# A change to a kernel

A Trainium2 kernel in raw Bass. Each change is traced through the code before it is run; then its result is given, and at the end why.

## The inputs

From the reference program:

~~~python
D_MODEL = 1024
BATCH = 1
SEQ = 512
DEPTH = 1
DEC_BATCH = 8
DEC_SEQ = 8
PAST_LEN = 4096
PAGE_SIZE = 128
MIX_WIDTH = D_MODEL
SGU_WIDTH = MIX_WIDTH // 2
CONV_WIDTH = MIX_WIDTH - SGU_WIDTH
SGU_HEADS = 4
SGU_HEAD_DIM = SGU_WIDTH // SGU_HEADS
CHUNK = 128
CONV_K = 31
MEM_TOKENS = 256
X_HEADS = 4
X_HEAD_DIM = D_MODEL // X_HEADS
FFN_DIM = 4 * D_MODEL
IN_COLS = 2 * SGU_WIDTH + 2 * CONV_WIDTH
EPS = 1e-6
kernel_name = 'hymba_sgu_conformer_macaron_decoder_step'
_drawn_inputs = setup_inputs
def setup_inputs(seed: int = 0) -> dict:
    key = jax.random.key(seed)
    ks = iter(jax.random.split(key, 48))
    def nrm(shape, scale):
        return jax.random.normal(next(ks), shape, jnp.float32) * scale
    def gain(shape):
        return 1.0 + nrm(shape, 0.02)
    L = DEPTH
    d = D_MODEL
    return {
        'x_prompt': nrm((BATCH, SEQ, d), 1.0),
        'x_sample': nrm((DEC_BATCH, DEC_SEQ, d), 1.0),
        'mem_prompt': nrm((BATCH, MEM_TOKENS, d), 1.0),
        'cache_mem_k': nrm((L, DEC_BATCH, MEM_TOKENS, X_HEADS, X_HEAD_DIM), 1.0),
        'cache_mem_v': nrm((L, DEC_BATCH, MEM_TOKENS, X_HEADS, X_HEAD_DIM), 1.0),
        'state_conv': nrm((L, DEC_BATCH, CONV_K - 1, CONV_WIDTH), 0.5),
        'ffn1_g_pre': gain((L, d)),
        'ffn1_w_gate': nrm((L, d, FFN_DIM), d ** -0.5),
        'ffn1_w_up': nrm((L, d, FFN_DIM), d ** -0.5),
        'ffn1_w_down': nrm((L, FFN_DIM, d), FFN_DIM ** -0.5),
        'ffn1_g_post': gain((L, d)),
        'mix_g_pre': gain((L, d)),
        'mix_w_in': nrm((L, d, IN_COLS), d ** -0.5),
        'sgu_ln_g': gain((L, SGU_WIDTH)),
        'sgu_ln_b': nrm((L, SGU_WIDTH), 0.02),
        'sgu_w_s': nrm((L, SGU_HEADS, CHUNK, CHUNK), CHUNK ** -0.5),
        'sgu_b_s': 1.0 + nrm((L, SGU_HEADS, CHUNK), 0.02),
        'conv_w': nrm((L, CONV_K, CONV_WIDTH), CONV_K ** -0.5),
        'conv_b': nrm((L, CONV_WIDTH), 0.02),
        'conv_ln_g': gain((L, CONV_WIDTH)),
        'conv_ln_b': nrm((L, CONV_WIDTH), 0.02),
        'mix_w_out': nrm((L, MIX_WIDTH, d), MIX_WIDTH ** -0.5),
        'mix_g_post': gain((L, d)),
        'mem_g': gain((L, d)),
        'xattn_g_pre': gain((L, d)),
        'xattn_w_q': nrm((L, d, X_HEADS * X_HEAD_DIM), d ** -0.5),
        'xattn_w_k': nrm((L, d, X_HEADS * X_HEAD_DIM), d ** -0.5),
        'xattn_w_v': nrm((L, d, X_HEADS * X_HEAD_DIM), d ** -0.5),
        'xattn_w_o': nrm((L, X_HEADS * X_HEAD_DIM, d), (X_HEADS * X_HEAD_DIM) ** -0.5),
        'xattn_g_post': gain((L, d)),
        'ffn2_g_pre': gain((L, d)),
        'ffn2_w_gate': nrm((L, d, FFN_DIM), d ** -0.5),
        'ffn2_w_up': nrm((L, d, FFN_DIM), d ** -0.5),
        'ffn2_w_down': nrm((L, FFN_DIM, d), FFN_DIM ** -0.5),
        'ffn2_g_post': gain((L, d)),
    }
def setup_inputs(seed=0):
    import zlib
    import numpy as np
    out = dict(_drawn_inputs(seed))
    spreads = {}
    factors = {'ffn1_g_pre': 3.885,
     'ffn1_g_post': 5.909,
     'sgu_ln_g': 8.091,
     'sgu_ln_b': 8.57,
     'sgu_b_s': 4.702,
     'conv_b': 4.197,
     'conv_ln_g': 7.084,
     'conv_ln_b': 8.0,
     'mix_g_post': 4.064,
     'mem_g': 2.911,
     'xattn_g_pre': 4.992,
     'xattn_g_post': 18.973,
     'ffn2_g_pre': 28.985,
     'ffn2_g_post': 47.087}
    for name, (base, spread) in spreads.items():
        noise = np.random.default_rng([zlib.crc32(name.encode()), seed]).standard_normal(out[name].shape)
        drawn = base * np.exp(spread * noise) if base else spread * noise
        out[name] = __import__('jax').numpy.asarray(drawn.astype(out[name].dtype))
    for name, factor in factors.items():
        out[name] = (out[name] * factor).astype(out[name].dtype)
    return out
~~~

## The kernel

This version passes the check below. Parts that the changes do not touch are left out, as marked.

~~~python
from contextlib import ExitStack
import concourse.bass as bass
from concourse import mybir
F32 = mybir.dt.float32
F32R = mybir.dt.float32r
ACT = mybir.ActivationFunctionType
ALU = mybir.AluOpType
AX_X = mybir.AxisListType.X
ds = bass.ds
PARTS = 2
PDT = F32R
PRODUCTS = [(0, 0), (0, 1), (1, 0)]
P = 128
D = 1024
KT = D // P
FFN = 4096
SEQ = 512
NB = 8
DEC = 8
T = SEQ + NB * DEC
HALF = T // 2
FOLD = T // 4
SPANS = FFN // 512
# ... lines 24 to 27 left out
CW = 512
CT = CW // P
# ... lines 30 to 35 left out
KH = KT // 2
# ... lines 37 to 50 left out
GROUPS = make_groups()
NG = len(GROUPS)
LAST_UP = NG - 3
# ... lines 54 to 134 left out
def build(nc, a, out):
# ... lines 136 to 145 left out
    with ctx:
        def sb(name, shape, dt=F32):
            return ctx.enter_context(nc.sbuf_tensor(name, shape, dt))
        def views(name, *tiles):
            size = 0
            found = {}
            for group in tiles:
                used = 0
                with ExitStack() as inner:
                    for n, shape, dt in group:
                        found[n] = inner.enter_context(nc.sbuf_tensor(n, shape, dt))
                        words = 1
                        for s in shape[1:]:
                            words *= s
                        used += words
                size = max(size, used)
            sb(name, [P, size])
            return found
        def sem(name):
            return ctx.enter_context(nc.semaphore(name))
        ident = sb("ident", [P, P])
        ones = sb("ones", [P, P])
        epst = sb("epst", [P, 3])
        gvec = sb("gvec", [P, 84])
        convw = sb("convw", [P, CT, TAPS + 1])
# ... lines 171 to 177 stand in the diff
        mx, sm = small[:, 0:16], small[:, 16:32]
        smx, ssm = small[:, 32:34], small[:, 34:36]
        mss = small[:, 36:38]
        bst, bag = small[:, 40:70], small[:, 70:80]
# ... lines 182 to 184 left out
        rr = views("region_r", [("R", [P, T], F32), ("acc", [P, T], F32)],
                   [("part6", [P, 2, HALF], F32)])
        rw = views("region_w", [("wp", [P, 2, PARTS, KT, P], PDT), ("kT", [P, KT, MEM], F32), ("vtok", [P, MT, D], F32)],
                   [("wu", [P, 7, PARTS, KH, P], PDT), ("q13", [P, 2, KH, P], F32)],
                   [("wp_", [P, 2, PARTS, KT, P], PDT), ("b12", [P, PARTS, KH, HALF], PDT)],
# ... lines 190 to 192 left out
        R, acc, part6 = (rr[k] for k in ("R", "acc", "part6"))
        wp, kT, vtok, wu, q13, b12, memT, v5 = (rw[k] for k in ("wp", "kT", "vtok", "wu", "q13", "b12", "memT", "v5"))
        above = PARTS * KT * T
        ra = views("region_a", [("nb", [P, 7, PARTS, KH, HALF], PDT)], [("n", [P, PARTS, KT, T], PDT)],
# ... lines 197 to 199 left out
                   [("xb", [P, 5 * PARTS * KH * HALF], PDT), ("ffn_x", [P, PARTS, KT, P], PDT)],
                   [("xc", [P, above], PDT), ("q_x", [P, PARTS, KT, P], PDT)],
                   [("a0", [P, above], F32), ("xin", [P, TT, D], F32)],
                   [("a1", [P, above], F32), ("sv", [P, TT, SGW], F32), ("glu", [P, CT, GLU_W], F32)],
# ... lines 204 to 207 left out
        rm = views("region_mid", [("mid", [P, PARTS, KT, T], PDT)], [("ktok", [P, MT, D], F32)],
                   [("mo", [P, PARTS, 7, 2, HALF], PDT), ("turned", [P, 4, HALF], F32)],
                   [("prob", [P, 2, HEADS, MEM], F32), ("k3", [P, MT, D], F32), ("qs", [P, KT, 2, 4 * 40], F32)],
                   [("taps0", [P, NB, DEC, TAPS], F32), ("spare0", [P, 4 * T - TAPS * NB * DEC], F32),
                    ("lng", [P, SGW], F32), ("lnb", [P, SGW], F32), ("straw", [120, 2, CW], F32),
                    ("taps1", [P, NB, DEC, TAPS], F32), ("spare1", [P, 8 * T - 2 * SGW - 2 * CW - TAPS * NB * DEC], F32)])
        rf = views("region_f", [("f", [P, KT, T], F32)],
                   [("ps", [P, MT, 2, HEADS, 4 * 40], F32)],
                   [("wsr", [P, 4, P], F32), ("graw", [84, P], F32), ("cwraw", [TAPS, CW], F32)])
        rt = views("region_t", [("sq", [P, 2, T], F32), ("sil", [P, 2, T], F32)],
# ... lines 218 to 228 left out
        slots = [ctx.enter_context(nc.psum_tensor(f"slot{i}", [P, 2, 512], F32)) for i in range(4)]
        HI0 = {"mix": 0, "att": 8}
        GATE0 = {"ffn1": 0, "glu0": 2, "glu1": 4, "ffn2": 6}
        STAGE = {"ffn1": 0, "ffn2": 1}
# ... lines 233 to 237 left out
        t1, t2, k1, k2 = slice(0, HALF), slice(HALF, T), slice(KH, KT), slice(0, KH)
        B11, B12, B21, B22 = f[:, k1, t1], f[:, k1, t2], f[:, k2, t1], f[:, k2, t2]
# ... lines 240 to 244 left out
        convb, clg, clb = ([gvec[:, CV0 + 4 * i + t:CV0 + 4 * i + t + 1] for t in range(CT)] for i in range(3))
        NORMED = {"ffn1": ra["ffn_x"], "glu0": rw["mix_x"], "q": ra["q_x"], "ffn2": ra["ffn_x"]}
        def weights(J):
            for name, place in NORMED.items():
                i = J - pl.base[name][0]
                if i in (1, 4):
                    return place
# ... lines 252 to 278 left out
        a11_hi, q13_hi, q2_hi, a2_hi, q4_hi = (sem(x) for x in ("a11_hi", "q13_hi", "q2_hi", "a2_hi", "q4_hi"))
        a11_lo, q13_lo, q2_lo, a2_lo, q4_lo = (sem(x) for x in ("a11_lo", "q13_lo", "q2_lo", "a2_lo", "q4_lo"))
        q1_hi, q1_lo = sem("q1_hi"), sem("q1_lo")
        q13_sum, q2_sum, q4_sum = (sem(x) for x in ("q13_sum", "q2_sum", "q4_sum"))
        p1_done, p5_done, p6_done, p2_done, p7_done, p4_done = (sem(f"p{i}_done") for i in (1, 5, 6, 2, 7, 4))
        p1_copied, p6_copied, p7_copied, c22_done = (sem(x) for x in ("p1_copied", "p6_copied", "p7_copied", "c22_done"))
        c21_silu, c11_silu, c22_silu, c12_silu = (sem(x) for x in ("c21_silu", "c11_silu", "c22_silu", "c12_silu"))
        c12_mul, c21_mul, c22_mul = (sem(x) for x in ("c12_mul", "c21_mul", "c22_mul"))
        s75_sum, s6_sum, s4_sum = (sem(x) for x in ("s75_sum", "s6_sum", "s4_sum"))
        mo_hi = {k: sem(f"mo{k}_hi") for k in ("3", "2", "1", "756", "4")}
        mo_lo = {k: sem(f"mo{k}_lo") for k in ("3", "2", "1", "756", "4")}
# ... lines 290 to 296 stand in the diff
        for s, parts in (("pre", ("squared", "recip", "summed", "hi", "ready")),
                         ("post", ("squared", "recip", "added", "scaled", "done"))):
            made = {x: sem(f"{s}_{x}") for x in parts}
# ... lines 300 to 323 left out
        def slot(u):
            return slots[u % 4]
# ... lines 326 to 329 left out
        def aux(name):
            return slot(pl.aux[name][1])
# ... lines 332 to 335 left out
        def sample_out(part, g):
            return mid[:, part, :, SEQ + 32 * g:SEQ + 32 * (g + 1)].rearrange("p (h d) t -> p d h t", d=2)
# ... lines 338 to 341 left out
        def spread_of(name, half):
            return aux(name)[:, 1, 0:HALF] if half else aux(name)[:, 0, FOLD:FOLD + HALF]
        def spread_over(name):
            return flat(aux(name))[:, FOLD:FOLD + 2 * (512 - FOLD)].rearrange("p (a b) -> p a b", a=2)[:, :, 0:HALF]
# ... lines 346 to 350 left out
        def wait_use_freed(eng, u):
            eng.wait_ge(slot_free[u % 4], u // 4 + 1)
# ... lines 353 to 388 left out
        def group_of(s):
            for name in ("ffn1", "ffn2"):
                n = s - pl.base[name][0] // 2 - PLAIN // 2
                if 0 <= n < NG:
                    return name, n
            return None
        def loaded_by(s):
            return 16 * (s // RAW + 1 + sum(group_of(i) is not None and is_kind(group_of(i)[1], "down")
# ... lines 397 to 399 left out
        def group_use(name, n, role):
            return pl.base[name][1] + PLAIN + USES[n][role]
        def group_count(name, n):
            return NG * STAGE[name] + n + 1
        def group_jobs(name, n):
            return pl.base[name][0] + PLAIN + 2 * (n + 1)
        def is_kind(n, kind):
            return 0 <= n < NG and GROUPS[n][0] == kind
        def pair_of(n):
            return 2 * GROUPS[n][1] + GROUPS[n][2]
        def pair_count(name, pair):
            return 2 * SPANS * STAGE[name] + pair + 1
        LAST_PAIR = 2 * SPANS - 1
        def turned_count(name, pair):
            return (LAST_PAIR + 2) * STAGE[name] + pair + 1
        def operand_count(name, k, pair):
            if k == "756" or k in ONE_BY_ONE:
                return (LAST_PAIR + 3) * STAGE[name] + pair + 1 + (ONE_BY_ONE.index(k) if k in ONE_BY_ONE else 0)
            return pair_count(name, pair)
        def rows_added(name):
# ... lines 420 to 427 stand in the diff
            u = group_use(name, n, "y")
            return slot_free[u % 4], u // 4 + 1
        def f_part(n, m, half):
            o = 4 * GROUPS[n][2]
            return f[:, o:o + 4, :].rearrange("p (q m) (h t) -> p m h q t", m=2, h=2)[:, m, half]
        def quarters(tile):
            return tile[:, :, :].rearrange("p e (h t) -> p (e h) t", h=2)
        def mo_place(k, part, pair):
            j = pair % 2
            if k == "756":
                return mo[:, part, 3:6, j]
            return mo[:, part, MO[{"3": P3, "2": P2, "1": P1, "4": P4, "7": P7, "5": P5, "6": P6}[k]], j]
# ... lines 440 to 442 left out
        def sample_window(ct, k):
            return glu[:, ct, GLU_S:GLU_W].rearrange("p (b k) -> p b k", b=NB)[:, :, k:k + DEC]
# ... lines 445 to 458 left out
        def _(sp):
            def load_slab(s, src, down=False):
                if s >= RAW:
# ... lines 462 to 464 left out
                    elif is_kv(before):
# ... lines 466 to 468 left out
                if down:
# ... lines 470 to 478 left out
            def load_ffn(name):
                s0 = pl.base[name][0] // 2
                gate, up = (w2[f"{name}_w_{x}"].rearrange("(t p) c -> p t c", p=P) for x in ("gate", "up"))
                down = w2[f"{name}_w_down"].rearrange("(s j r p) (o c) -> s o p r j c", j=2, r=2, p=P, c=512)
# ... lines 483 to 488 left out
                for n, (kind, span, i, _) in enumerate(GROUPS):
                    if kind == "down":
                        load_slab(group_slab(name, n), down[span, i], True)
                    else:
                        load_slab(group_slab(name, n), hidden(up if kind == "up" else gate, 2 * span + i))
                if name == "ffn1":
                    sp.wait_ge(job_done, group_jobs(name, LAST_UP))
# ... lines 496 to 499 left out
            sp.dma_start(xin[0:NB * DEC, 4], x_s).then_inc(ld_xs, 16)
# ... lines 501 to 516 left out
            sp.dma_start(y_sample.rearrange("b s d -> (b s) d"), ytok[0:NB * DEC, 4]).then_inc(y_stored, 16)
# ... lines 518 to 522 left out
        def _(pool):
# ... lines 524 to 540 left out
            for b in range(NB):
                o = slice(b * DEC, (b + 1) * DEC)
                pool.dma_start(bd[o, :, o], wsT[0:DEC, :, 0:DEC]).then_inc(ld_bd, 16)
            pool.dma_start(bsb[:, :, :], a["sgu_b_s"].partition_broadcast(P).rearrange("p l h i -> p (l h) i")).then_inc(ld_bs, 16)
            def ffn(name):
                def sum_q2(n):
                    s = group_slab(name, n)
                    pool.wait_ge(a11_lo, group_count(name, n))
                    pool.wait_ge(q13_sum, group_count(name, n))
                    nc.gpsimd.tensor_tensor(a11_of(s), a11_of(s), q13[:, 0], ALU.add).then_inc(q2_sum, 1)
                def sum_q4(n):
# ... lines 552 to 575 stand in the diff
                        nc.gpsimd.tensor_scalar(f[:, i], f[:, i], gain["ffn2_g_post"][i], None, ALU.mult).then_inc(y_gained, 1)
            ffn("ffn1")
            wait_aux(pool, "post1")
            nc.gpsimd.memset(glu[:, :, 0:LEFT], 0.0).then_inc(glu_zero, 1)
# ... lines 580 to 583 left out
            pool.dma_start(cs_s[0, :, 0:LEFT - DEC, :], a["state_conv"][0, :, DEC:LEFT, :]).then_inc(stored, 16)
            pool.wait_ge(sv_b, TT)
            pool.dma_start(cv_p[0, 0, :, :], sv[:, 3]).then_inc(stored, 16)
            pool.dma_start(cv_s.rearrange("l b s c -> (l b s) c"), sv[0:NB * DEC, 4]).then_inc(stored, 16)
# ... lines 588 to 592 left out
            pool.dma_start(cs_p[0, 0, :, :], osm[64:64 + LEFT, :]).then_inc(stored, 16)
            pool.dma_start(cs_s[0, :, LEFT - DEC:LEFT, :], osm[0:NB * DEC, :]).then_inc(stored, 16)
# ... lines 595 to 597 left out
            for b in (1, 2, 3, 0, 4, 5, 6, 7):
# ... lines 599 to 602 left out
                elif b < 4:
# ... lines 604 to 608 left out
            for b in (0, 1, 5, 2, 3, 4):
                if b < 3:
                    wait_aux(pool, f"ktb{4 + b}")
                elif b == 5:
# ... lines 613 to 620 left out
        def _(act):
            def prepare(J, products=None):
# ... lines 623 to 628 left out
                elif last_user(J) is not None:
# ... lines 630 to 695 left out
            def ffn(name, post, beside=None):
# ... lines 697 to 709 left out
                def first_pair():
                    act.wait_ge(normed, KT * STAGE[name] + KH)
                    b_high(nb[:, P2, 0], B21)
                    b_high(nb[:, P3, 0], B22)
                    act.wait_ge(normed, KT * (STAGE[name] + 1))
# ... lines 715 to 722 left out
                def second_pair():
                    for k, (dst, src) in enumerate(((P5, B11), (P7, B12), (P6, B22))):
                        act.wait_ge(turned_b, 4 * STAGE[name] + k + 1)
                        b_high(nb[:, dst, 0], src)
                    for e in range(2):
# ... lines 728 to 731 left out
                        free(nc.scalar.activation(halves(sil[:, e]), slot(u0 + 4 + e)[:, :, 0:HALF], ACT.Silu), u0 + 4 + e)
                        if e == 0:
                            act.wait_ge(turned_b, 4 * STAGE[name] + 4)
# ... lines 735 to 753 left out
                    nc.scalar.activation(wu[:, P3, 0], a11_of(group_slab(name, n)), ACT.Copy).then_inc(q4_hi, 1)
                def x_of(n):
                    x = slot(group_use(name, n, "x"))
                    return x[:, :, 0:HALF] if is_kind(n, "down") else x[:, 0, 0:HALF]
# ... lines 758 to 765 stand in the diff
                    u = group_use(name, n, "y")
                    act.wait_ge(p1_done, group_count(name, n))
                    act.wait_ge(slot_free[u % 4], u // 4)
                    before = GATES_BEFORE[n]["y"]
                    if before is not None:
# ... lines 771 to 797 stand in the diff
                    nc.scalar.activation(gate_c[:, 1, t1], slot(group_use(name, n, "x"))[:, 0, 0:HALF], ACT.Silu, scale=-1.0)\
                        .then_inc(c21_silu, 1)
                def silu_c11(n):
# ... lines 801 to 806 left out
                    free(nc.scalar.activation(gate_c[:, 0, t1], y_of(n), ACT.Silu), group_use(name, n, "y"))
                def silu_rest(n):
                    wait_use_freed(act, group_use(name, n, "x"))
                    nc.scalar.activation(gate_c[:, 0, t2], gate_c[:, 0, t2], ACT.Silu).then_inc(c12_silu, 1)
                    act.wait_ge(c22_done, group_count(name, n))
                    nc.scalar.activation(gate_c[:, 1, t2], gate_c[:, 1, t2], ACT.Silu, scale=-1.0).then_inc(c22_silu, 1)
# ... lines 813 to 830 left out
                def first_group():
# ... lines 832 to 841 left out
                    copy_p1(0)
                    conv_high("1", 1, made_plain(1, 1))
                    high_a11(1)
# ... lines 845 to 851 stand in the diff
                    if is_kind(n - 1, "gate"):
                        silu_rest(n - 1)
                    if turn:
# ... lines 855 to 861 stand in the diff
                        if more:
                            high_q2(n + 1)
# ... lines 864 to 870 stand in the diff
                        act.wait_ge(p7_done, group_count(name, n))
                        high_q13(n + 1)
                        if n != LAST_UP and not is_kind(n, "down"):
                            copy_p1(n + 1)
                    if turn:
                        conv_late(n - 1)
                    if is_kind(n, "up"):
                        conv_early(n)
                    if more:
                        act.wait_ge(p4_done, group_count(name, n))
                        high_a2(n + 1)
                        if is_kind(n, "down"):
                            copy_p1(n + 1)
                    if n == NG - 2:
                        warm(ACT.Sqrt)
                    if is_kind(n, "gate"):
                        silu_c21(n)
                    if n == LAST_UP:
                        last_up(n)
                    elif more:
                        if n + 2 < NG:
# ... lines 892 to 897 left out
                def square_part(m, half):
                    dst = fsq[:, 4:8, :].rearrange("p (q m) (h t) -> p m h q t", m=2, h=2)[:, m, half]
                    nc.scalar.activation(dst, f_part(NG - 1, m, half), ACT.Square).then_inc(f_squared, 1)
# ... lines 901 to 903 left out
                def last_group(n, behind):
                    first = n - 1
                    if behind:
# ... lines 907 to 913 stand in the diff
                    square_part(0, 1)
                    act.wait_ge(p7_copied, group_count(name, n))
                    square_part(1, 0)
                    if behind:
                        prepare(behind + 1, (p4_done, group_count(name, n)))
                    else:
                        for q in range(2):
                            gain_rows(sil[:, q], 4 + 2 * q, t2)
                    wait_use_freed(act, group_use(name, n, "z"))
                    square_part(0, 0)
                    wait_use_freed(act, group_use(name, n, "x"))
                    square_part(1, 1)
                    if not behind:
                        for k, half in ((6, t1), (8, t2)):
                            act.wait_ge(f_squared, 8 * STAGE[name] + k)
# ... lines 929 to 933 left out
                for n in range(NG - 1):
                    group(n)
                behind = J0 + FFN_JOBS
                last_group(NG - 1, behind if name == "ffn1" else None)
# ... lines 938 to 1170 left out
        def _(dve):
            V = nc.vector
            def prepare(J):
# ... lines 1174 to 1177 left out
                V.tensor_tensor(weights(J)[:, 1], raw[:, s % RAW, :, (J % 2) * P:(J % 2 + 1) * P],
                                weights(J)[:, 0].bitcast(F32), ALU.subtract).then_inc(wlo, 1)
# ... lines 1180 to 1190 left out
            def low_part(pre, g, t, dst=n):
                dve.wait_ge(*normed_to(pre, "hi", t + 1))
                V.scalar_tensor_tensor(out=dst[:, 1, t], in0=h[:, t], scalar=gain[g][t], in1=dst[:, 0, t].bitcast(F32),
                                       op0=ALU.mult, op1=ALU.subtract).then_inc(sums[pre]["ready"], 1)
            def post_norm(post, g, pre=None, gpre=None, dst=n, behind=None):
# ... lines 1196 to 1203 left out
                def added(t):
                    dve.wait_ge(*normed_to(post, "scaled", t + 1))
                    V.tensor_tensor(h[:, t], h[:, t], f[:, t], ALU.add).then_inc(sums[post]["done"], 1)
# ... lines 1207 to 1238 left out
            def ffn(name, post, g_pre):
                J0, u0 = pl.base[name]
                def b_low(k, dst, src):
                    dve.wait_ge(b_hi, 8 * STAGE[name] + k + 1)
                    V.tensor_tensor(dst[:, 1], src, dst[:, 0].bitcast(F32), ALU.subtract).then_inc(b_lo, 1)
# ... lines 1244 to 1247 left out
                def sum_75(pair):
                    V.tensor_tensor(turned[:, 0:2], quarters(sil)[:, 0:4:3], quarters(sil)[:, 2:3].to_broadcast([P, 2, HALF]),
                                    ALU.subtract).then_inc(s75_sum, 1)
                def sum_5(pair):
                    V.tensor_tensor(turned[:, 1], quarters(sil)[:, 3], quarters(sil)[:, 2], ALU.subtract).then_inc(s75_sum, 1)
                def sum_7(pair):
                    V.tensor_tensor(turned[:, 0], quarters(sil)[:, 0], quarters(sil)[:, 2], ALU.subtract).then_inc(s75_sum, 1)
                def sum_6(pair):
                    dve.wait_ge(s75_sum, turned_count(name, pair))
                    V.scalar_tensor_tensor(out=turned[:, 2], in0=turned[:, 1], scalar=-1.0, in1=quarters(sil)[:, 0],
                                           op0=ALU.mult, op1=ALU.subtract).then_inc(s6_sum, 1)
                def sum_4(pair):
# ... lines 1260 to 1262 left out
                    V.scalar_tensor_tensor(out=turned[:, 3], in0=turned[:, 2], scalar=-1.0, in1=quarters(sil)[:, 1],
                                           op0=ALU.mult, op1=ALU.subtract).then_inc(s4_sum, 1)
# ... lines 1265 to 1267 left out
                def first_pair():
# ... lines 1269 to 1281 left out
                    dve.wait_ge(normed, KT * (STAGE[name] + 1))
# ... lines 1283 to 1300 left out
                def second_pair():
                    base = 4 * STAGE[name]
                    dve.wait_ge(b_lo, 8 * STAGE[name] + 4)
                    V.tensor_tensor(B11, B11, B12, ALU.subtract).then_inc(turned_b, 1)
                    dve.wait_ge(turned_b, base + 1)
                    V.tensor_tensor(B12, B22, B12, ALU.subtract).then_inc(turned_b, 1)
                    dve.wait_ge(turned_b, base + 2)
                    V.scalar_tensor_tensor(out=B22, in0=B11, scalar=-1.0, in1=B22, op0=ALU.mult, op1=ALU.subtract)\
                        .then_inc(turned_b, 1)
                    dve.wait_ge(turned_b, base + 3)
                    V.scalar_tensor_tensor(out=B21, in0=B22, scalar=-1.0, in1=B21, op0=ALU.mult, op1=ALU.subtract)\
# ... lines 1312 to 1324 left out
                def sum_q13(n):
# ... lines 1326 to 1329 left out
                    V.tensor_tensor(q13[:, :, :, :], a22_and_a11(s), a21_twice(s), ALU.add).then_inc(q13_sum, 1)
                def low_a11(n):
                    dve.wait_ge(a11_hi, group_count(name, n))
                    V.tensor_tensor(wu[:, P1, 1], a11_of(group_slab(name, n)), wu[:, P1, 0].bitcast(F32), ALU.subtract)\
                        .then_inc(a11_lo, 1)
                def low_q13(n):
                    dve.wait_ge(q13_hi, group_count(name, n))
                    V.tensor_tensor(wu[:, P5:P7 + 1:P7 - P5, 1], q13[:, :, :, :], wu[:, P5:P7 + 1:P7 - P5, 0].bitcast(F32),
                                    ALU.subtract).then_inc(q13_lo, 1)
                def low_q2(n):
                    dve.wait_ge(q2_hi, group_count(name, n))
                    V.tensor_tensor(wu[:, P6, 1], a11_of(group_slab(name, n)), wu[:, P6, 0].bitcast(F32), ALU.subtract)\
                        .then_inc(q2_lo, 1)
                def low_a2(n):
                    dve.wait_ge(a2_hi, group_count(name, n))
                    V.tensor_tensor(wu[:, P2:P4 + 1:P4 - P2, 1], a2_of(group_slab(name, n)),
                                    wu[:, P2:P4 + 1:P4 - P2, 0].bitcast(F32), ALU.subtract).then_inc(a2_lo, 1)
                def low_q4(n):
                    dve.wait_ge(q4_hi, group_count(name, n))
                    V.tensor_tensor(wu[:, P3, 1], a11_of(group_slab(name, n)), wu[:, P3, 0].bitcast(F32), ALU.subtract)\
                        .then_inc(q4_lo, 1)
                def c_of(n):
                    return up_c if is_kind(n, "up") else gate_c
# ... lines 1353 to 1359 stand in the diff
                    dve.wait_ge(p6_copied, group_count(name, n))
                    dve.wait_ge(job_done, group_jobs(name, n))
                    free(V.tensor_tensor(c_of(n)[:, 0, t2], slot(u)[:, 1, 0:HALF], part6[:, n % 2], ALU.add), u)
                def multiply_c11(n):
                    dve.wait_ge(*y_freed(name, n - 1))
                    dve.wait_ge(p2_done, group_count(name, n))
                    u = group_use(name, n, "y")
                    free(V.tensor_tensor(up_c[:, 0, t1], slot(u)[:, 0, 0:HALF], gate_c[:, 0, t1], ALU.mult), u)
                def multiply_c22(n):
                    pair = pair_of(n)
                    dve.wait_ge(c22_silu, gated_count(name, pair))
                    dve.wait_ge(c22_done, group_count(name, n))
                    V.scalar_tensor_tensor(out=up_c[:, 1, t2], in0=up_c[:, 1, t2], scalar=-1.0, in1=gate_c[:, 1, t2],
                                           op0=ALU.mult, op1=ALU.mult).then_inc(c22_mul, 1)
                def multiply_c21(n):
# ... lines 1375 to 1377 left out
                    V.scalar_tensor_tensor(out=up_c[:, 1, t1], in0=slot(group_use(name, n, "x"))[:, 0, 0:HALF], scalar=-1.0,
                                           in1=gate_c[:, 1, t1], op0=ALU.mult, op1=ALU.mult).then_inc(c21_mul, 1)
                def multiply_c12(n):
                    dve.wait_ge(c12_silu, gated_count(name, pair_of(n)))
                    wait_use_freed(dve, group_use(name, n, "x"))
                    V.tensor_tensor(up_c[:, 0, t2], up_c[:, 0, t2], gate_c[:, 0, t2], ALU.mult).then_inc(c12_mul, 1)
# ... lines 1384 to 1401 left out
                def bank(n, role):
                    return slot(group_use(name, n, role))[:, :, 0:HALF]
                def take_y(n):
                    u = group_use(name, n, "y")
                    dve.wait_ge(p2_done, group_count(name, n))
                    if adds(n):
                        free(V.tensor_tensor(f_part(n, 0, 1), bank(n, "y"), f_part(n, 0, 1), ALU.add), u)
                    else:
                        dve.wait_ge(b_lo, 8 * (STAGE[name] + 1))
                        free(V.tensor_copy(f_part(n, 0, 1), bank(n, "y")), u)
# ... lines 1412 to 1419 stand in the diff
                    u = group_use(name, n, "x")
                    dve.wait_ge(p4_done, group_count(name, n))
                    if adds(n):
                        free(V.tensor_tensor(f_part(n, 1, 1), f_part(n, 1, 1), bank(n, "x"), ALU.subtract), u)
                    else:
# ... lines 1425 to 1434 stand in the diff
                    sum_q13(0)
                    wait_use_freed(dve, u0 + 4)
                    multiply(6, 0)
                    low_a11(0)
                    dve.wait_ge(q1_hi, STAGE[name] + 1)
                    V.tensor_tensor(wu[:, P5, 1], q13[:, 0], wu[:, P5, 0].bitcast(F32), ALU.subtract).then_inc(q1_lo, 1)
# ... lines 1441 to 1444 left out
                    V.tensor_tensor(wu[:, P7, 1], q13[:, 1], wu[:, P7, 0].bitcast(F32), ALU.subtract).then_inc(q13_lo, 1)
# ... lines 1446 to 1457 left out
                def group(n):
                    more, down, up = n + 1 < NG, is_kind(n, "down"), is_kind(n, "up")
                    turn = is_kind(n - 1, "up") and n - 1 != LAST_UP
                    if n == LAST_UP + 1:
# ... lines 1462 to 1469 left out
                    elif more:
                        sum_q13(n + 1)
                    if turn:
                        late_sum(n - 1)
# ... lines 1474 to 1488 stand in the diff
                    if more:
                        low_q13(n + 1)
                    if n == 0:
                        conv_low("4", 1)
                    if turn:
                        conv_low("2", pair_of(n - 1))
                        conv_low("4", pair_of(n - 1))
                    if n == LAST_UP:
# ... lines 1497 to 1499 left out
                    if down:
                        take_x(n)
                    if more and n != LAST_UP:
# ... lines 1503 to 1505 left out
                    if n == LAST_UP:
# ... lines 1507 to 1512 left out
                    else:
# ... lines 1514 to 1516 left out
                        if n + 2 < NG:
                            low_a11(n + 2)
                        if down:
                            take_z(n)
                        else:
                            take_c12(n)
                        if more:
# ... lines 1524 to 1530 stand in the diff
                    dve.wait_ge(c22_done, group_count(name, n))
                    dve.wait_ge(p7_done, group_count(name, n))
                    V.tensor_tensor(f_part(n, 1, 0), f_part(n, 1, 0), bank(n, "x"), ALU.subtract).then_inc(p7_copied, 1)
                def add_rows(cols, k, place, start=None):
                    dve.wait_ge(f_squared, 8 * STAGE[name] + k)
                    if added[0] > rows_added(name) - ROW_SUMS[name]:
                        dve.wait_ge(f_added, added[0])
                    V.tensor_tensor(facc[:, cols], facc[:, cols] if start is None else fsq[:, start, cols], fsq[:, place, cols], ALU.add)\
                        .then_inc(f_added, 1)
                    added[0] += 1
                def last_group(n, behind):
                    take_p5(n)
                    take_second(n)
# ... lines 1544 to 1546 left out
                    take_third(n)
# ... lines 1548 to 1550 left out
                    for i in (4, 6) if not behind else ():
                        add_rows(t2, 5, i)
# ... lines 1553 to 1561 left out
                for n in range(NG - 1):
                    group(n)
                last_group(NG - 1, J0 + FFN_JOBS if name == "ffn1" else None)
# ... lines 1565 to 1576 left out
            free_aux(V.tensor_copy(convw[:, :, 0:TAPS], eight(aux("convw"))[:, 0:CT, 0:TAPS]), "convw")
# ... lines 1578 to 1611 left out
            def conv(pair, beside):
                for e in range(2):
                    wait_use_freed(dve, pl.base[f"glu{pair}"][1] + 2 + e)
                for k in range(TAPS):
# ... lines 1616 to 1618 left out
                    for e in range(2):
# ... lines 1620 to 1622 left out
                        if k == 0:
                            V.tensor_scalar(dst, src, w, convb[ct], ALU.mult, ALU.add).then_inc(conv_step, 1)
# ... lines 1625 to 1663 left out
            def spatial_scale():
# ... lines 1665 to 1668 left out
                for i in range(TT):
                    m = token_tile(i)[1]
                    V.scalar_tensor_tensor(out=sv[0:m, i], in0=sv[0:m, i], scalar=bag[0:m, 2 * i:2 * i + 1], in1=lng[0:m, :],
                                           op0=ALU.subtract, op1=ALU.mult).then_inc(sv_n, 1)
                dve.wait_ge(sv_rs, 1)
                for i in range(TT):
                    m = token_tile(i)[1]
                    dve.wait_ge(sv_n, i + 1)
                    V.scalar_tensor_tensor(out=sv[0:m, i], in0=sv[0:m, i], scalar=vrs[0:m, i:i + 1], in1=lnb[0:m, :],
                                           op0=ALU.mult, op1=ALU.add).then_inc(sv_b, 1)
# ... lines 1679 to 1691 left out
            def gated_low(t):
                dve.wait_ge(mid_hi, HI0["mix"] + t + 1)
                V.tensor_tensor(mid[:, 1, t], sil[:, t % 2], mid[:, 0, t].bitcast(F32), ALU.subtract).then_inc(mid_ready, 1)
# ... lines 1695 to 1796 left out
            wait_use_freed(dve, group_use("ffn2", NG - 1, "z"))
# ... lines 1798 to 1810 left out
        def _(pe):
# ... lines 1812 to 1846 left out
            def turn(name, tiles):
# ... lines 1848 to 1887 left out
            def sum_rest(name):
# ... lines 1889 to 1891 left out
                for tiles, strips, count in (((4, 6), (2, 3), 5), ((5, 7), (0, 1), 6), ((4, 6), (0, 1), 7), ((5, 7), (2, 3), 8)):
                    pe.wait_ge(f_squared, 8 * STAGE["ffn1"] + count)
# ... lines 1894 to 1911 left out
            def jobs_normed(name, pre, count, src=n, order=ABREAST):
                J, u = pl.base[name]
                def part(i, t):
# ... lines 1915 to 1937 left out
            def ffn(name, pre):
# ... lines 1939 to 1952 left out
                def wait_hidden(n, k):
                    if is_kind(n, "down"):
                        if GROUPS[n][1] < SPANS - 1 and k in ONE_BY_ONE:
                            k = "756"
                        pe.wait_ge(mo_lo[k], operand_count(name, k, 2 * GROUPS[n][1] + 1))
                def x_of(n):
                    return slot(group_use(name, n, "x"))
# ... lines 1960 to 1983 left out
                def p5(n):
# ... lines 1985 to 1989 left out
                    else:
                        pe.wait_ge(q1_lo, STAGE[name] + 1)
# ... lines 1992 to 2002 left out
                def p7(n):
                    pe.wait_ge(p6_copied, count(n))
# ... lines 2005 to 2008 left out
                def p4(n, last=False):
                    pe.wait_ge(p7_copied, count(n))
                    wait_hidden(n, "4")
                    product(n, P4, x_of(n), False, [job_done, p4_done] if last else [p4_done])
                def p3(n, last=True):
                    pe.wait_ge(c22_done, count(n))
# ... lines 2015 to 2027 left out
                def last_groups():
# ... lines 2029 to 2040 left out
                    pe.wait_ge(mo_lo["756"], operand_count(name, "756", 2 * SPANS - 2))
# ... lines 2042 to 2060 left out
                def operand_ready(kt):
                    if kt in (0, KH):
                        pe.wait_ge(b_lo, 8 * STAGE[name] + (4 if kt else 2))
                for i in range(4, 8):
                    job(name, i, operand, operand_ready if i == 4 else None)
                pe.wait_ge(b_lo, 8 * STAGE[name] + 8)
# ... lines 2067 to 2117 left out
            def spatial(heads):
                pe.wait_ge(sv_b, TT)
                pe.wait_ge(masked, 1)
                pe.wait_ge(ld_bd, 16 * NB)
# ... lines 2122 to 2213 left out
            for b in range(NB):
# ... lines 2215 to 2221 left out
                ins.then_inc(vs_used if b < NB - 1 else filled, 1)
# ... lines 2223 to 2235 left out
            first = start_job("o", 0)
# ... lines 2237 to 2241 left out
            half_job(*first, 1).then_inc(job_done, 1)
# ... lines 2243 to 2256 left out
            def sum_rows():
                pe.wait_ge(f_added, rows_added("ffn2"))
                pe.wait_ge(f_squared, 8 * STAGE["ffn2"] + 7)
                for i in range(TT):
                    o, m = token_tile(i)
                    if i == 2:
                        pe.wait_ge(f_squared, 8 * STAGE["ffn2"] + 8)
# ... lines 2264 to 2303 left out
~~~

## The check

Each version is built for the chip and then run in the instruction-level simulator with its race detector on. The run must end, and the outputs must be finite and agree with the reference within bounds. A version can fail by a data race, a semaphore race, a deadlock, NaN or inf, wrong values, a read of memory that it has not written, or a refusal by the build. The simulator fills memory that was never written with NaN and refuses most reads of bytes that still belong to an earlier tile.

## Change 1, to the kernel above

~~~diff
--- before.py
+++ after.py
@@ -171,7 +171,7 @@
         wsT = sb("wsT", [P, 4, P])
         bd = sb("bd", [NB * DEC, 4, NB * DEC])
         bsb = sb("bsb", [P, 4, P])
-        ro = views("region_o", [("osm", [P, CW], F32), ("gsm", [P, CT, NB * DEC], F32)], [("part7", [P, 2, HALF], F32)])
+        ro = views("region_o", [("osm", [P, CW], F32), ("gsm", [P, CT, NB * DEC], F32)], [("part7", [P, HALF], F32)])
         osm, gsm, part7 = (ro[k] for k in ("osm", "gsm", "part7"))
         small = sb("small", [P, 112])
         folded = sb("folded", [P, FOLD])
@@ -290,7 +290,6 @@
         ONE_BY_ONE = ("5", "6", "7")
         for k in ONE_BY_ONE:
             mo_hi[k], mo_lo[k] = mo_hi["756"], mo_lo["756"]
-        f12_part, f22_part = (sem(x) for x in ("f12_part", "f22_part"))
         f_squared, f_added = sem("f_squared"), sem("f_added")
         gated, mid_hi, mid_ready = sem("gated"), sem("mid_hi"), sem("mid_ready")
         sums = {}
@@ -420,8 +419,6 @@
             return sum(ROW_SUMS[x] for x in STAGE if STAGE[x] <= STAGE[name])
         def gated_count(name, pair):
             return (2 * SPANS - 2) * STAGE[name] + pair - 1
-        def down_count(name, n):
-            return (2 * SPANS - 3) * STAGE[name] + 2 * GROUPS[n][1] + GROUPS[n][2] - 1
         def adds(n):
             return is_kind(n, "down") and GROUPS[n][1] > 0
         def y_freed(name, n):
@@ -552,24 +549,13 @@
                     s = group_slab(name, n)
                     pool.wait_ge(q2_lo, group_count(name, n))
                     nc.gpsimd.tensor_tensor(a11_of(s), a12_of(s), a11_of(s), ALU.add).then_inc(q4_sum, 1)
-                def add_p6(n):
-                    pool.wait_ge(p6_copied, group_count(name, n))
-                    nc.gpsimd.tensor_tensor(f_part(n, 0, 0), f_part(n, 0, 0), part6[:, :, :], ALU.add).then_inc(f12_part, 1)
-                def subtract_p7(n):
-                    pool.wait_ge(p7_copied, group_count(name, n))
-                    pool.wait_ge(c22_done, group_count(name, n))
-                    nc.gpsimd.tensor_tensor(f_part(n, 1, 0), f_part(n, 1, 0), part7[:, :, :], ALU.subtract).then_inc(f22_part, 1)
                 sum_q2(0)
                 sum_q4(0)
                 for n in range(NG):
                     if n + 1 < NG:
                         sum_q2(n + 1)
-                    if adds(n) and n + 1 < NG:
-                        add_p6(n)
                     if n + 1 < NG:
                         sum_q4(n + 1)
-                    if adds(n) and n + 1 < NG:
-                        subtract_p7(n)
                 if name == "ffn2":
                     pool.wait_ge(f_squared, 8 * STAGE[name] + 4)
                     for i in range(4):
@@ -758,8 +744,6 @@
                 def y_of(n):
                     y = slot(group_use(name, n, "y"))
                     return y[:, :, 0:HALF] if is_kind(n, "down") else y[:, 0, 0:HALF]
-                def part_of(n, part, place):
-                    return part[:, :, :] if is_kind(n, "down") else part[:, place]
                 def wait_f_free():
                     act.wait_ge(b_lo, 8 * (STAGE[name] + 1))
                 def copy_p1(n):
@@ -771,27 +755,19 @@
                         act.wait_ge(c21_silu, gated_count(name, pair_of(before)))
                     nc.scalar.activation(y_of(n), x_of(n), ACT.Copy).then_inc(p1_copied, 1)
                 def copy_p6(n):
-                    if adds(n - 1):
-                        act.wait_ge(f12_part, down_count(name, n - 1))
-                    elif adds(n):
-                        wait_use_freed(act, group_use(name, n - 1, "x"))
                     act.wait_ge(p6_done, group_count(name, n))
-                    if is_kind(n, "down") and not adds(n):
+                    if is_kind(n, "down"):
                         wait_f_free()
                         dst = f_part(n, 0, 0)
                     else:
-                        dst = part_of(n, part6, n % 2)
+                        dst = part6[:, n % 2]
                     nc.scalar.activation(dst, x_of(n), ACT.Copy).then_inc(p6_copied, 1)
                 def copy_p7(n):
-                    if adds(n - 1):
-                        act.wait_ge(f22_part, down_count(name, n - 1))
-                    elif adds(n):
-                        act.wait_ge(c22_done, group_count(name, n - 1))
                     act.wait_ge(p7_done, group_count(name, n))
-                    if is_kind(n, "down") and not adds(n):
+                    if is_kind(n, "down"):
                         ins = nc.scalar.activation(f_part(n, 1, 0), x_of(n), ACT.Copy, scale=-1.0)
                     else:
-                        ins = nc.scalar.activation(part_of(n, part7, 0), x_of(n), ACT.Copy)
+                        ins = nc.scalar.activation(part7[:, :], x_of(n), ACT.Copy)
                     ins.then_inc(p7_copied, 1)
                 def silu_c21(n):
                     act.wait_ge(p4_done, group_count(name, n))
@@ -845,7 +821,8 @@
                     high_q4(0)
                 def group(n):
                     more, turn = n + 1 < NG, is_kind(n - 1, "up") and n - 1 != LAST_UP
-                    copy_p6(n)
+                    if not adds(n):
+                        copy_p6(n)
                     if n == LAST_UP + 1:
                         conv_high("7", LAST_PAIR, (s75_sum, turned_count(name, LAST_PAIR) + 1))
                         conv_high("4", LAST_PAIR, (s4_sum, pair_count(name, LAST_PAIR)))
@@ -855,7 +832,7 @@
                         conv_sums(n - 1)
                     elif n == 0:
                         conv_high("756", 1, (s6_sum, pair_count(name, 1)))
-                    if turn or n in (0, LAST_UP + 1):
+                    if turn or n == 0:
                         copy_p7(n)
                         if n == 0:
                             conv_high("4", 1, (s4_sum, pair_count(name, 1)))
@@ -864,7 +841,8 @@
                     else:
                         if more:
                             high_q2(n + 1)
-                        copy_p7(n)
+                        if not adds(n):
+                            copy_p7(n)
                     if is_kind(n, "gate"):
                         silu_c11(n)
                     if more:
@@ -907,7 +885,6 @@
                         prepare(behind, (p5_done, group_count(name, n)))
                     for role in ("y", "x", "z"):
                         wait_use_freed(act, group_use(name, first, role))
-                    act.wait_ge(f22_part, down_count(name, first))
                     for i in range(4):
                         square_rows(i)
                     wait_use_freed(act, group_use(name, n, "y"))
@@ -1353,7 +1330,7 @@
                 def take_c22(n):
                     dve.wait_ge(p7_copied, group_count(name, n))
                     dve.wait_ge(p5_done, group_count(name, n))
-                    V.tensor_tensor(c_of(n)[:, 1, t2], slot(group_use(name, n, "x"))[:, 1, 0:HALF], part7[:, 0], ALU.add)\
+                    V.tensor_tensor(c_of(n)[:, 1, t2], slot(group_use(name, n, "x"))[:, 1, 0:HALF], part7[:, :], ALU.add)\
                         .then_inc(c22_done, 1)
                 def take_c12(n):
                     u = group_use(name, n, "x")
@@ -1412,8 +1389,6 @@
                 def take_p5(n):
                     if not adds(n):
                         dve.wait_ge(p7_copied, group_count(name, n))
-                    elif GROUPS[n][1] > 1:
-                        dve.wait_ge(f22_part, down_count(name, n - 6) if n < NG - 2 else down_count(name, n - 5))
                     dve.wait_ge(p5_done, group_count(name, n))
                     V.tensor_tensor(f_part(n, 1, 0), f_part(n, 1, 0), bank(n, "z"), ALU.subtract).then_inc(c22_done, 1)
                 def take_x(n):
@@ -1425,10 +1400,7 @@
                         free(V.tensor_scalar(f_part(n, 1, 1), bank(n, "x"), -1.0, None, ALU.mult), u)
                 def take_z(n):
                     u = group_use(name, n, "z")
-                    if adds(n) and n < NG - 1:
-                        dve.wait_ge(f12_part, down_count(name, n))
-                    else:
-                        dve.wait_ge(p6_copied, group_count(name, n))
+                    dve.wait_ge(p6_copied, group_count(name, n))
                     dve.wait_ge(job_done, group_jobs(name, n))
                     free(V.tensor_tensor(f_part(n, 0, 0), bank(n, "z"), f_part(n, 0, 0), ALU.add), u)
                 def first_group():
@@ -1474,15 +1446,18 @@
                         conv_low("756", pair_of(n - 1))
                     if adds(n):
                         take_p5(n)
+                        take_second(n)
                     if down:
                         take_y(n)
                     if up:
                         multiply_c11(n)
                     if more:
                         low_q2(n + 1)
-                    if down and not adds(n):
+                    if adds(n):
+                        take_third(n)
+                    elif down:
                         take_p5(n)
-                    elif n and not down:
+                    elif n:
                         take_c22(n)
                     if up:
                         multiply_c22(n)
@@ -1524,7 +1499,6 @@
                             low_q4(n + 1)
                 added = [rows_added(name) - ROW_SUMS[name]]
                 def take_second(n):
-                    dve.wait_ge(f12_part, down_count(name, n - 5))
                     dve.wait_ge(p6_done, group_count(name, n))
                     V.tensor_tensor(f_part(n, 0, 0), f_part(n, 0, 0), bank(n, "x"), ALU.add).then_inc(p6_copied, 1)
                 def take_third(n):
~~~

### Trace

1. The diff, hunk by hunk.
- `part7` goes from `[P, 2, HALF]` to `[P, HALF]` in region_o.
- `f12_part` and `f22_part` are deleted, and so is `down_count`.
- Pool loses `add_p6` and `subtract_p7`.
- ACT: `part_of` is deleted; `copy_p6` and `copy_p7` lose their pool waits and are skipped for `adds(n)`; the early `copy_p7` at `LAST_UP + 1` goes; `last_group` loses its `f22_part` wait.
- DVE: `take_c22` reads `part7[:, :]`; `take_p5`, `take_z` and `take_second` lose pool waits; `group` now calls `take_second` and `take_third` for each adding group.

2. Space and names. region_o holds osm (512 words) and gsm (4 × 64 = 256), 768 words in all; part7 falls from 576 to 288, so the region keeps its size. `part7[:, :]` is `[P, 288]`, matching `slot(...)[:, 1, 0:HALF]`. part6 stays `[P, 2, HALF]` with `n % 2`. No printed line of the new version uses a deleted name. `take_second` and `take_third` are defined after `group`, but before `for n in range(NG - 1): group(n)` runs, so the closures resolve.

3. Which groups add? GROUPS is left out. The old waits place a half's previous down group at `n - 6`, or at `n - 5` for the last two, and `LAST_UP = NG - 3`. So downs sit at NG-2, NG-1, NG-7, NG-6, and NG-13, NG-12 before them. Between NG-6 and NG-2 lie three groups ending in the last up. A span has two gates and two ups, so one gate must lie before the two downs: up, gate, down, down, up, gate, up.

4. Can the unguarded `copy_p7(n)` in the `turn` branch hit an adding group? That would increment p7_copied twice and overwrite f. `turn` needs `is_kind(n - 1, "up") and n - 1 != LAST_UP`. In the order of step 3 an up is followed by a gate, except the last up, which the condition excludes. At NG-2 the new condition `turn or n == 0` is false, so the else branch with its guard is taken. Each group increments p6_copied and p7_copied once.

5. Two engines now increment p6_copied and p7_copied. Can a wait be met by the wrong increment? Take n adding and n+1 an up. DVE raises p6_copied to count n. PE has `pe.wait_ge(p6_copied, count(n))` in p7(n), and only after that reaches the products of n+1, so ACT's `act.wait_ge(p6_done, group_count(name, n))` for n+1 follows that increment. For p7_copied, p4(n) waits `p7_copied, count(n)`, again ahead of p7(n+1). From ACT to DVE (gate to down, and the last up to the down at NG-2) the same two PE waits separate the increments.

6. Does DVE block in a cycle? For adding n it runs take_p5 (p5_done), take_second (p6_done), take_y (p2_done), low_q2(n+1), take_third (c22_done, p7_done). p7 needs p6_copied, which take_second has given, and q13_lo(n), given in the previous group. low_q2(n+1) needs q2_hi, hence q2_sum, hence a11_lo(n+1) from `low_a11(n + 2)` one group earlier (except at NG-2), and q13_sum(n+1), issued before take_p5. ACT reaches high_q2(n+1) without waiting for take_third. Then ACT waits p7_done(n) before high_q13(n+1), and DVE does low_q13(n+1) only after take_third. Pool's sum_q4 needs only q2_lo. No cycle. At NG-2, p7 also needs conv_low of "7"; the DVE branch `if n == LAST_UP + 1` stands before take_p5, but its lines 1462 to 1469 are left out.

7. Accumulation order in f. take_second reads f_part(n, 0, 0), last written by take_z(n-6), which frees its slot. p6_done(n) comes from PE, which has since reused that slot, so the read is ordered through PE and not by queue order alone. That matters, since the Trainium skill's Vector page warns that its DRAIN does not make a same-engine read-after-write safe. take_third reads what take_p5 wrote, and `take_third` waits c22_done(n). take_p5(n) reads what take_third(n-6) wrote; p4(n-6) waited on that p7_copied and p5_done(n) is later. take_z waits p6_copied(n). For span 1 the predecessors are ACT's copies and DVE's take_p5 and take_z of span 0, ordered by the same PE chain.

8. Values. Before: part6 = x, then f + part6; now f + bank x. Before: f − part7; now f − bank x. The arithmetic is identical. Shapes are `[P, 2, HALF]` both ways, with one PSUM tensor input each, which VectorE permits. Bank conflicts: take_second reads x between p6_done and p7, which waits p6_copied; take_third reads x between p7_done and p4, which waits p7_copied. So PE is kept off x during both reads.

9. Removed waits on part6 and part7. Pool no longer reads either, so the f12_part and f22_part waits on ACT lose their purpose. part7's only reader is take_c22, whose c22_done is waited for by p3 of that group, ahead of the next p7. part6 keeps its alternation for gates and ups. In ACT's last_group, square_rows needs all of f's first half: y, x and z freed cover three quarters; for f_part(1, 0), take_x frees x after p4_done, and p4 waited p7_copied from take_third. That closes it.

10. What else did the skipped copy_p6 give ACT? It waited p6_done(n) just before `high_q2(n + 1)`, which writes `wu[:, P6, 0]`, the operand of p6(n). Now, for adding n, the printed call site has no such wait. The chain through q2_sum does not show p6_done(n): a11_lo(n+1) and q13_sum(n+1) can both precede it. Low parts are safe, since take_second precedes low_q2. The body of high_q2 lies in lines 735 to 753, left out, so a p6_done wait there can be neither shown nor denied. The neighbouring call sites carry `act.wait_ge(p7_done, ...)` and `act.wait_ge(p4_done, ...)` of their own. The p7_done one was redundant after copy_p7, so operand reuse seems guarded apart from the copies.

11. Weighing. Counts, order on f, PSUM access, values and progress all close. The riskiest new access is take_third's update of f_part(n, 1, 0), closed by its c22_done and p7_done waits and by `pe.wait_ge(p7_copied, count(n))` in p4. The open point is the overwrite of `wu[:, P6, 0]`; were it unguarded, a data race would come first. No printed line establishes that fault, so the forecast is a pass with that reservation.

Verdict before the run: it passes the check (chance of passing: 69 in 100).

### Result

The version failed with a data race.

~~~text
RaceCondition: Single-core race (core 0)
WRITE(wu) without proper synchronization with prior op READ(wu) which is PE instruction #1089, but this WRITE is only synchronized with PE instructions through #1075.
Prior Instruction I-9411 :  PE Matmult out=[dt.float32@slot0_set:[[1024, 128], [1, 288]]] in=[dt.float32r@mo_set+6912:[[8064, 128], [1, 288]], dt.float32r@wu_set+2048:[[7168, 128], [1, 128]]] start_tensor_calc=False stop_tensor_calc=False tile_size=(128, 128) tile_position=(0, 0) 
Current Instruction I-1226 : ACT Activation wait:S[q2_sum]>=9 out=[dt.float32r@wu_set+2048:[[7168, 128], [1, 512]]] in=[dt.float32@raw_set+1024:[[4096, 128], [256, 4], [1, 128]], 0, 1, 0] func=ActivationFunctionType.Copy  update:S[q2_hi]++1
~~~

## Trying a fix

Step 10 found it: ACT's I-1226 is `high_q2(8)`, waiting only `q2_sum>=9`, and it overwrites `wu[:, P6, 0]` under PE #1089, p6 of adding group 7. The repair must restore ACT's `p6_done` wait; `copy_p6`'s former place covers both branches, and high_q13 keeps its `p7_done` wait.

~~~diff
--- before.py
+++ after.py
@@ -822,5 +822,7 @@
                 def group(n):
                     more, turn = n + 1 < NG, is_kind(n - 1, "up") and n - 1 != LAST_UP
-                    if not adds(n):
+                    if adds(n):
+                        act.wait_ge(p6_done, group_count(name, n))
+                    else:
                         copy_p6(n)
                     if n == LAST_UP + 1:
~~~

ACT again waits for p6 of the adding group before `high_q2(n + 1)`, so the overwrite follows the read. The same wait stood at this place inside `copy_p6`, so no count changes and no new cycle should arise. `high_q13` and `high_a2` keep printed waits. What remains is a second fault hidden by this one, in left-out waits or in the DVE order at NG-2, where `take_third` now needs p7 early; that seems less likely than a pass. Chance of passing: 83 in 100.

The patched version passed the check.

The run confirms the diagnosis: with ACT's `p6_done` wait restored, the race on `wu` is gone and no second fault shows (the patched version was not run on a chip). The patch cures the fault. The wait stands earlier than the overwrite needs: `silu_rest(n - 1)` after a gate and, at NG-2, the two `conv_high` calls come behind it too. It could also stand directly before `high_q2(n + 1)`. "must restore" is too strong: an ACT wait for `p6_copied` of the same group would order the write as well, since `take_second` raises it only after its own wait for `p6_done` (not run). The bodies of `high_q2` and of PE's p6 are left out; that no other wait of ACT covers the read comes from the message.

## Why change 1 failed

The deciding rule is the simulator's race check: a write must be ordered after the earlier read of the same bytes. Before the change, the wait inside `copy_p6(n)` gave ACT that order; `take_second` moved it to DVE, where it orders `low_q2` but not ACT.

A chip could be harmed (not run): the Trainium skill's architecture page calls unsynchronised concurrent access a real hazard, so a P6 product could use the next group's weights.

The trace in hindsight. Step 10 reached the place, but closed on "so operand reuse seems guarded apart from the copies", which nothing had established, and step 11 forecast a pass.

The printed call sites pointed the other way. `high_q13(n + 1)` follows `act.wait_ge(p7_done, group_count(name, n))` and `high_a2(n + 1)` follows `act.wait_ge(p4_done, group_count(name, n))`: these reuse waits are written at the call. `high_q2(n + 1)` has none there. Read as a pattern, the two waits make the missing one suspect.

Step 6 counted "ACT reaches high_q2(n+1) without waiting for take_third" only as progress, though the same freedom lets ACT run ahead of PE. Step 9 checked the removed f12_part and f22_part waits and the reuse of part6, part7 and f; the wait inside the skipped copy mattered more. Step 7 writes n-6 for the predecessor; for the last two groups it is n-5, as step 3 has it, and the order argued there still holds.

To carry over. When an operation moves to another engine, list every wait the old engine executed inside it and check the reads and writes which follow on that engine: the copy's `p6_done` wait also protected the weight buffer that ACT refilled next.
